# A change to a kernel

A Trainium2 kernel in Tile. Each change is traced through the code before it is run; then its result is given, and at the end why.

## The inputs

From the reference program:

~~~python
D_MODEL = 1024
BATCH = 1
SEQ = 512
DEPTH = 1
CHUNK = 64
HEAD_DIM = 64
N_HEADS_A = 8
N_HEADS_B = 8
WIDTH_A = N_HEADS_A * HEAD_DIM
WIDTH_B = N_HEADS_B * HEAD_DIM
LEFT_CHUNKS = 8
BAND = (LEFT_CHUNKS + 1) * CHUNK
MAX_REL = 128
N_REL = 2 * MAX_REL + 1
SB_BLOCK = 128
N_EXPERTS = 16
N_GROUPS = 4
EXPERTS_PER_GROUP = N_EXPERTS // N_GROUPS
TOP_K = 2
D_EXPERT = 512
ALPHA = (2 * DEPTH) ** 0.25
BETA_INIT = (8 * DEPTH) ** -0.25
LN_EPS = 1e-5
SPLIT_A = 3 * WIDTH_A
SPLIT_B = SPLIT_A + 3 * WIDTH_B
PROJ_COLS = SPLIT_B + 2 * D_MODEL
kernel_name = "hybrid_chunked_relpos_stickbreaking_grouped_moe_deepnorm"
_drawn_inputs = setup_inputs
def setup_inputs(seed: int = 0) -> dict:
    key = jax.random.key(seed)
    ks = jax.random.split(key, 16)
    f32 = jnp.float32
    col_scale = np.ones((PROJ_COLS,), np.float32)
    col_scale[2 * WIDTH_A:3 * WIDTH_A] = BETA_INIT
    col_scale[SPLIT_A + 2 * WIDTH_B:SPLIT_B] = BETA_INIT
    x = jax.random.normal(ks[0], (BATCH, SEQ, D_MODEL), f32)
    w_in = jax.random.normal(ks[1], (DEPTH, D_MODEL, PROJ_COLS), f32) * D_MODEL ** -0.5 * jnp.asarray(col_scale)
    rel_bias = jax.random.normal(ks[2], (DEPTH, N_HEADS_A, N_REL), f32) * 0.1
    w_up_a = jax.random.normal(ks[3], (DEPTH, WIDTH_A, D_MODEL), f32) * WIDTH_A ** -0.5 * BETA_INIT
    w_up_b = jax.random.normal(ks[4], (DEPTH, WIDTH_B, D_MODEL), f32) * WIDTH_B ** -0.5 * BETA_INIT
    w_out = jax.random.normal(ks[5], (DEPTH, D_MODEL, D_MODEL), f32) * D_MODEL ** -0.5 * BETA_INIT
    ln1_g = 1.0 + 0.02 * jax.random.normal(ks[6], (DEPTH, D_MODEL), f32)
    ln1_b = 0.02 * jax.random.normal(ks[7], (DEPTH, D_MODEL), f32)
    w_router = jax.random.normal(ks[8], (D_MODEL, N_EXPERTS), f32) * D_MODEL ** -0.5
    b_router = 0.01 * jax.random.normal(ks[9], (N_EXPERTS,), f32)
    w_gate = jax.random.normal(ks[10], (DEPTH, N_EXPERTS, D_MODEL, D_EXPERT), f32) * D_MODEL ** -0.5 * BETA_INIT
    w_up = jax.random.normal(ks[11], (DEPTH, N_EXPERTS, D_MODEL, D_EXPERT), f32) * D_MODEL ** -0.5 * BETA_INIT
    w_down = jax.random.normal(ks[12], (DEPTH, N_EXPERTS, D_EXPERT, D_MODEL), f32) * D_EXPERT ** -0.5 * BETA_INIT
    ln2_g = 1.0 + 0.02 * jax.random.normal(ks[13], (DEPTH, D_MODEL), f32)
    ln2_b = 0.02 * jax.random.normal(ks[14], (DEPTH, D_MODEL), f32)
    return {"x": x, "w_in": w_in, "rel_bias": rel_bias, "w_up_a": w_up_a, "w_up_b": w_up_b,
            "w_out": w_out, "ln1_g": ln1_g, "ln1_b": ln1_b, "w_router": w_router,
            "b_router": b_router, "w_gate": w_gate, "w_up": w_up, "w_down": w_down,
            "ln2_g": ln2_g, "ln2_b": ln2_b}
def setup_inputs(seed=0):
    import zlib
    import numpy as np
    out = dict(_drawn_inputs(seed))
    spreads = {}
    factors = {'rel_bias': 8.0, 'w_up_a': 4.006, 'b_router': 16.346, 'ln2_g': 7.529, 'ln2_b': 7.885}
    for name, (base, spread) in spreads.items():
        noise = np.random.default_rng([zlib.crc32(name.encode()), seed]).standard_normal(out[name].shape)
        drawn = base * np.exp(spread * noise) if base else spread * noise
        out[name] = __import__('jax').numpy.asarray(drawn.astype(out[name].dtype))
    for name, factor in factors.items():
        out[name] = (out[name] * factor).astype(out[name].dtype)
    return out
~~~

## The kernel

This version passes the check below. Parts that the changes do not touch are left out, as marked.

~~~python
from contextlib import ExitStack
import concourse.bass as bass
import concourse.tile as tile
from concourse import mybir
from concourse._compat import with_exitstack
F32 = mybir.dt.float32
F32R = mybir.dt.float32r
BF = mybir.dt.bfloat16
I32 = mybir.dt.int32
AF = mybir.ActivationFunctionType
OP = mybir.AluOpType
AX = mybir.AxisListType
P = 128
S = 512
D = 1024
KT = D // P
NT = S // P
HD = 64
NE = 16
DE = 512
CAP = 128
ALPHA = 2.0 ** 0.25
EPS = 1e-5
SCALE = HD ** -0.5
NEG = -1.0e30
BIG = 16384
TINY = 2.0 ** -126
NG = 8
NRAW = 24
GB = 1
NRAW3 = 11
AHEAD = 4
LOADC = 2, 0
KEEPX = 6
SPX = 1
GATHERS = ((2, 3), (3, 5)), (), ((2, 3),), ((2, 3),)
RAW1 = 2
EARLY = 2
RING = 4
NXG = 2
LASTP = 180
WARM = 8
# ... lines 43 to 46 left out
def kernel_body(ctx: ExitStack, tc: tile.TileContext, xT, x, wq, wv, relr, wupa, wupb, wout,
                      ln1g, ln1b, wrt, brt, gbc, wg, wu, wd, ln2g, ln2b, out):
    nc = tc.nc
    PSUM = bass.MemoryType.PSUM
    def sb(name, bufs=1, side="left"):
        return tc.tile_pool(name=name, bufs=bufs, side=side, reuse_waits="tile")
    def ps(name):
        return tc.tile_pool(name=name, bufs=1, space=PSUM, reuse_waits="tile")
    const = ctx.enter_context(sb("const"))
    ring = ctx.enter_context(sb("ring"))
    dram = ctx.enter_context(tc.tile_pool(name="dram", bufs=1, space=bass.MemoryType.DRAM))
    ctx.enter_context(nc.allow_non_contiguous_dma(reason="row layouts"))
    x1d = dram.tile([S, D], F32, name="x1d")
    x1k = dram.tile([S, D], F32, name="x1k")
    jp = const.tile([P, P], I32, name="jp")
    nc.gpsimd.iota(jp, pattern=[[1, P]], base=0, channel_multiplier=-1)
    ident = const.tile([P, P], F32, name="ident")
    nc.vector.tensor_scalar(ident, jp, 0.0, None, op0=OP.is_equal)
    identb = const.tile([P, P], BF, name="identb")
    nc.vector.tensor_scalar(identb, jp, 0.0, None, op0=OP.is_equal)
    sbmask = const.tile([P, P], BF, name="sbmask")
    nc.vector.tensor_scalar(sbmask, jp, 0.0, NEG, op0=OP.is_ge, op1=OP.mult)
    tri = const.tile([P, P], BF, name="tri")
    nc.vector.tensor_scalar(tri, jp, 0.0, None, op0=OP.is_gt)
    mhalf = const.tile([P, 1], F32, name="mhalf")
    nc.gpsimd.memset(mhalf, -0.5)
    ones = const.tile([P, P], BF, name="ones")
    nc.gpsimd.memset(ones, 1.0)
    onesf = const.tile([P, P], F32, name="onesf")
    nc.gpsimd.memset(onesf, 1.0)
    slots = const.tile([P, P], F32, name="slots")
    nc.gpsimd.iota(slots, pattern=[[1, P]], base=1, channel_multiplier=0,
                   allow_small_or_imprecise_dtypes=True)
    off4 = const.tile([P, NT], F32, name="off4")
    nc.gpsimd.iota(off4, pattern=[[-P, NT]], base=1, channel_multiplier=0,
                   allow_small_or_imprecise_dtypes=True)
    c4 = const.tile([P, 4], F32, name="c4")
    nc.gpsimd.iota(c4, pattern=[[-1, 4]], base=4, channel_multiplier=0, allow_small_or_imprecise_dtypes=True)
    tie = const.tile([P, 4, 4], F32, name="tie")
    nc.gpsimd.iota(tie, pattern=[[-1, 4], [1, 4]], base=0, channel_multiplier=0, allow_small_or_imprecise_dtypes=True)
    nc.vector.tensor_scalar(tie, tie, 0.0, -TINY, op0=OP.is_lt, op1=OP.mult)
    tokf = const.tile([P, NT, NE], F32, name="tokf")
    nc.gpsimd.iota(tokf, pattern=[[P, NT], [0, NE]], base=BIG, channel_multiplier=1,
                   allow_small_or_imprecise_dtypes=True)
    part = const.tile([P, 1], BF, name="part")
    nc.gpsimd.iota(part, pattern=[[0, 1]], base=0, channel_multiplier=1, allow_small_or_imprecise_dtypes=True)
    aux = const.tile([P, NT], BF, name="aux")
    nc.gpsimd.iota(aux, pattern=[[P, NT]], base=-BIG, channel_multiplier=0,
                   allow_small_or_imprecise_dtypes=True)
    ordered, pe_order = [False], [False]
    def ko(ins):
        pe = pe_order[0] and ins.ins.engine == mybir.EngineType.PE
        return tc.keep_in_program_order(ins) if ordered[0] or pe else ins
    def split_hi(raw, eng="a"):
        hi = ring.tile([P, 1024], F32R, name="whi", bufs=RING)
        lo = ring.tile([P, 1024], F32R, name="wlo", bufs=RING)
        if eng == "a":
            ko(nc.scalar.activation(hi, raw, AF.Copy))
        else:
            ko(nc.vector.tensor_copy(hi, raw))
        return raw, hi, lo
    def split_lo(raw, hi, lo, eng="v"):
        e = nc.vector if eng == "v" else nc.gpsimd
        ko(e.tensor_tensor(lo, raw, hi.bitcast(F32), op=OP.subtract))
        return hi, lo
    def split(raw, eng="a", leng="v"):
        return split_lo(*split_hi(raw, eng), leng)
    def split_w(src):
        raw = raw1.tile([P, 1024], F32, name="raw", bufs=RAW1)
        nc.sync.dma_start(raw, src)
        return split(raw)
    def busy(o, n):
        for _ in range(n):
            ko(nc.tensor.matmul(o.rearrange("p (k f) -> p k f", k=4), ones, ones[:, None, :].to_broadcast([P, 4, P]),
                                start=True, stop=True))
    def mm3(o, ahi, alo, bhi, blo, start, stop):
        ko(nc.tensor.matmul(o, ahi, bhi, start=start, stop=False))
        ko(nc.tensor.matmul(o, ahi, blo, start=False, stop=False))
        ko(nc.tensor.matmul(o, alo, bhi, start=False, stop=stop))
    e_r1 = ExitStack()
    raw1 = e_r1.enter_context(sb("raw1", side="right"))
    e_o = ExitStack()
    opool = e_o.enter_context(sb("o", side="right"))
    e_x = ExitStack()
    xpool = e_x.enter_context(sb("xt", side="right"))
    e_g = ExitStack()
    gpool = e_g.enter_context(sb("gates", side="right"))
    e_at = ExitStack()
    at = e_at.enter_context(sb("at", side="right"))
    aps = e_at.enter_context(ps("aps"))
    xhi = xpool.tile([P, KT, S], F32R, name="xhi")
    xlo = xpool.tile([P, KT, S], F32R, name="xlo")
    VT = []
    OH = [opool.tile([P, 4, S], F32R, name=f"ohi{b}") for b in range(2)]
    OL = [opool.tile([P, 4, S], F32R, name=f"olo{b}") for b in range(2)]
    def load_x(c, first):
        raw = at.tile([P, 1024], F32, name="xr", bufs=2)
        if c == 0:
            w = raw1.tile([P, 1024], F32, name="raw", bufs=RAW1)
            hi = ring.tile([P, 1024], F32R, name="whi", bufs=RING)
            lo = ring.tile([P, 1024], F32R, name="wlo", bufs=RING)
            parts = [slice(0, 512), slice(512, 1024)]
        else:
            parts = [slice(0, 1024)]
        for k, cs in enumerate(parts):
            n = 2 // len(parts)
            nc.sync.dma_start(raw[:, cs].rearrange("p (k t) -> p k t", k=n),
                              xT[(2 * c + k) * P:(2 * c + k + n) * P].rearrange("(k p) t -> p k t", p=P))
            if c == 0:
                nc.scalar.dma_start(w[:, cs], first[:, cs])
        for k in range(2):
            cs = slice(k * 512, (k + 1) * 512)
            nc.scalar.activation(xhi[:, 2 * c + k], raw[:, cs], AF.Copy)
            nc.vector.tensor_tensor(xlo[:, 2 * c + k], raw[:, cs], xhi[:, 2 * c + k].bitcast(F32), op=OP.subtract)
            if c == 0:
                nc.scalar.activation(hi[:, cs], w[:, cs], AF.Copy)
                nc.vector.tensor_tensor(lo[:, cs], w[:, cs], hi[:, cs].bitcast(F32), op=OP.subtract)
        return (hi, lo) if c == 0 else None
    def values(b):
        VT.append(at.tile([P, NT, 512], F32, name=f"v{b}"))
        acc = [aps.tile([P, 512], F32, name="s" if i < 2 else "tp", bufs=2) for i in range(NT)]
        for c in range(4):
            w = load_x(c, wv[b, c]) if b == 0 else None
            hi, lo = w or split_w(wv[b, c])
            for k in range(2):
                for i in range(NT):
                    kt = 2 * c + k
                    ts = slice(i * P, (i + 1) * P)
                    mm3(acc[i], xhi[:, kt, ts], xlo[:, kt, ts], hi[:, k * 512:(k + 1) * 512],
                        lo[:, k * 512:(k + 1) * 512], kt == 0, kt == KT - 1)
        for i in range(NT):
            nc.scalar.activation(VT[b][:, i], acc[i], AF.Copy)
    def project(col, done, psum=None):
        st = {}
        def step(kt):
            if kt == 0:
                st["w"] = split_w(wq[col])
                st["o"] = psum() if psum else aps.tile([P, S], F32, name="pj", bufs=3)
            hi, lo = st["w"]
            cs = slice(kt * P, (kt + 1) * P)
            mm3(st["o"], hi[:, cs], lo[:, cs], xhi[:, kt], xlo[:, kt], kt == 0, kt == KT - 1)
            if kt == KT - 1:
                done(st["o"])
        return [lambda kt=kt: step(kt) for kt in range(KT)]
    def qk_proj(b, pr):
        heads = [[], []]
        sgn = -SCALE if b == 0 else SCALE
        def q_done(pq):
            for h in range(2):
                hs = slice(h * HD, (h + 1) * HD)
                q = at.tile([P, S], F32R, name="q", bufs=4)
                nc.scalar.activation(q[0:HD], pq[hs], AF.Copy, scale=sgn)
                nc.vector.scalar_tensor_tensor(q[HD:P], pq[hs], sgn, q[0:HD].bitcast(F32),
                                               op0=OP.mult, op1=OP.subtract)
                heads[h].append(q)
        def k_done(pk):
            for h in range(2):
                hs = slice(h * HD, (h + 1) * HD)
                k1 = at.tile([P, S], F32R, name="k1", bufs=4)
                k2 = at.tile([P, S], F32R, name="k2", bufs=4)
                for z in range(2):
                    nc.scalar.activation(k1[z * HD:(z + 1) * HD], pk[hs], AF.Copy)
                for z in range(2):
                    nc.vector.tensor_tensor(k2[z * HD:(z + 1) * HD], pk[hs], k1[0:HD].bitcast(F32),
                                            op=OP.subtract)
                heads[h] += [k1, k2]
        return project(12 * b + pr, q_done), project(12 * b + 4 + pr, k_done), heads
    def scores(hd, i, mask):
        q, k1, k2 = hd
        n = (i + 1) * P
        nn = max(n, 256)
        s = aps.tile([P, S], F32, name="s", bufs=2)
        qs = q[:, i * P:(i + 1) * P]
        ko(nc.tensor.matmul(s[:, :nn], qs, k1[:, :nn], start=True, stop=False))
        ko(nc.tensor.matmul(s[:, :nn], qs, k2[:, :nn], start=False, stop=not mask))
        if mask:
            ko(nc.tensor.matmul(s[:, n - P:n], identb, sbmask, start=False, stop=True))
        return s
    class Head:
        def __init__(self, b, pr, h, hd):
            self.b, self.h, self.head, self.hd = b, h, 2 * pr + h, hd
            self.p, self.off = [], 0
        def S(self, i):
            (self.softmax if self.b == 0 else self.sticks)(i)
        def softmax(self, i):
            if i == 0:
                self.tb = at.tile([P, S], F32, name="bt", bufs=2)
                nc.sync.dma_start(self.tb, relr[self.head])
                nc.gpsimd.tensor_scalar(self.tb, self.tb, -1.0, 1.0, op0=OP.mult, op1=OP.mult)
                nc.gpsimd.memset(self.tb[0:HD, S - HD:S], -NEG)
                self.st = at.tile([P, 3, NT], F32, name="st", bufs=2)
            st = self.st
            n = (i + 1) * P
            s = scores(self.hd, i, False)
            l = at.tile([P, S], F32, name="l", bufs=2)
            nc.vector.tensor_tensor_reduce(l[:, :n], s[:, :n], self.tb[:, S - n:], scale=1.0, scalar=-NEG,
                                           op0=OP.add, op1=OP.min, accum_out=st[:, 0, i:i + 1])
            p = at.tile([P, S], F32, name="p", bufs=6)
            nc.scalar.activation(p[:, :n], l[:, :n], AF.Exp, bias=st[:, 0, i:i + 1], scale=-1.0,
                                 accum_out=st[:, 1, i:i + 1])
            nc.vector.reciprocal(st[:, 2, i:i + 1], st[:, 1, i:i + 1])
            nc.gpsimd.tensor_scalar(p[:, :n], p[:, :n], st[:, 2, i:i + 1], 1.0, op0=OP.mult, op1=OP.mult)
            self.p.append(p)
        def sticks(self, i):
            n = (i + 1) * P
            s = scores(self.hd, i, True)
            kp = at.tile([P, S], F32, name="l", bufs=2)
            nc.scalar.activation(kp[:, :n], s[:, :n], AF.Sigmoid, scale=-1.0)
            bt = at.tile([P, S], F32, name="bt", bufs=2)
            nc.scalar.activation(bt[:, :n], s[:, :n], AF.Sigmoid)
            g = at.tile([P, S], F32, name="g", bufs=2)
            nc.vector.tensor_tensor_scan(g[:, :n][:, ::-1], kp[:, :n][:, ::-1], kp[:, :n][:, ::-1],
                                         1.0, op0=OP.mult, op1=OP.bypass)
            p = at.tile([P, S], F32, name="p", bufs=6)
            nc.gpsimd.tensor_tensor(p[:, :n - 1], bt[:, :n - 1], g[:, 1:n], op=OP.mult)
            nc.gpsimd.memset(p[:, n - 1:n], 0.0)
            self.p.append(p)
        def T(self, u):
            if u == 0:
                self.pT = at.tile([P, 1280], F32, name="pT", bufs=2)
            tp = aps.tile([P, S], F32, name="tp", bufs=2)
            n = S - u * P
            for k, (i, j) in enumerate([(i, u) for i in range(u, NT)] + [(3, 3)] * (u == 2)):
                ko(nc.tensor.transpose(tp[:, k * P:(k + 1) * P], self.p[i][:, j * P:(j + 1) * P], ident))
            n += P * (u == 2)
            o = self.pT[:, self.off:self.off + n]
            if (u + self.h) % 2:
                nc.scalar.activation(o, tp[:, :n], AF.Copy)
            else:
                nc.vector.tensor_copy(o, tp[:, :n])
            self.off += n
    logits = []
    def gate(c, b, g, psum=None):
        def done(pg):
            if phase[0]:
                nc.scalar.activation(g, pg, AF.Sigmoid)
            else:
                nc.scalar.activation(g, pg, AF.Copy)
                logits.append(g)
        return project(24 + 8 * b + c, done, psum)
    early, queue, phase = {}, [], [0]
    for n in range(NG):
        c, b = divmod(n, 2)
        early[c, b] = gpool.tile([P, S], F32, name=f"ge{n}")
        queue += gate(c, b, early[c, b])
    def run(steps, n=KT):
        for f in steps[:n]:
            f()
        del steps[:n]
    pe_order[0] = True
    pairs = [(b, pr) for b in range(2) for pr in range(4)]
    busy(aps.tile([P, S], F32, name="pv", bufs=1), WARM)
    values(0)
    Q, K, heads = qk_proj(*pairs[0])
    run(Q)
    run(K)
    values(1)
    heads_ = []
    def products(pi):
        b, pr = pairs[pi]
        pv = aps.tile([P, S], F32, name="pv", bufs=1)
        off = 0
        for j in range(NT):
            n = S - j * P
            for h in range(2):
                H = heads_[2 * pi + h]
                hs = slice(h * HD, (h + 1) * HD)
                cs = slice(H.head * HD, (H.head + 1) * HD)
                ko(nc.tensor.matmul(pv[hs, j * P:], VT[b][:, j, cs], H.pT[:, off:off + n],
                                    start=j == 0, stop=j == NT - 1))
            off += n
        nc.scalar.activation(OH[b][:, pr], pv, AF.Copy)
        nc.vector.tensor_tensor(OL[b][:, pr], pv, OH[b][:, pr].bitcast(F32), op=OP.subtract)
    for k in range(2 * len(pairs)):
        b, pr = pairs[k // 2]
        if k == 8:
            phase[0] = 1
            for g in logits:
                nc.scalar.activation(g, g, AF.Sigmoid)
        H = Head(b, pr, k % 2, heads[k % 2])
        if k % 2 == 0:
            nxt = None
            if k // 2 + 1 < len(pairs):
                Q, K, nxt = qk_proj(*pairs[k // 2 + 1])
                F = [Q, K]
            else:
                F = [queue, queue]
        else:
            heads = nxt
        f = F[k % 2]
        heads_.append(H)
        prev = heads_[k - 1] if k else None
        run(queue, 1)
        if k > 2 and k % 2:
            products(k // 2 - 1)
        if prev:
            prev.T(0)
        run(queue, 1)
        H.S(0)
        run(f, 1)
        H.S(1)
        run(f, 1)
        if prev:
            prev.T(1)
        run(f, 1)
        H.S(2)
        run(f, 2)
        H.S(3)
        if prev:
            prev.T(2)
        run(f, 3)
    run(queue, 2)
    H.T(0)
    run(queue, 2)
    H.T(1)
    run(queue, 2)
    H.T(2)
    run(queue, 3)
    products(7)
    run(queue, len(queue))
    pe_order[0] = False
    e_at.close()
    e_m = ExitStack()
    keep = ctx.enter_context(sb("keep"))
    raw3 = ctx.enter_context(sb("raw3"))
    x1p = e_m.enter_context(sb("x1"))
    mp = e_m.enter_context(sb("m"))
    mps = e_m.enter_context(ps("mps"))
    xn = [raw3.tile([P, D], F32, name=f"raw{NRAW + 8 + i}") for i in range(NT)]
    lnw = x1p.tile([P, 2, D], F32, name="lnw")
    nc.scalar.dma_start(lnw[:, 0], ln1g.to_broadcast([P, D]))
    nc.scalar.dma_start(lnw[:, 1], ln1b.to_broadcast([P, D]))
    wr = mp.tile([P, KT, NE], F32, name="wr")
    nc.scalar.dma_start(wr, wrt.rearrange("(k p) e -> p k e", p=P))
    gb = mp.tile([P, 2, KT], F32, name="gb")
    nc.scalar.dma_start(gb, gbc)
    br = mp.tile([1, NE], F32, name="br")
    nc.scalar.dma_start(br, brt)
    wrb = mp.tile([P, KT, NE], F32, name="wrb")
    nc.gpsimd.tensor_tensor(wrb, wr, gb[:, 1, :, None].to_broadcast([P, KT, NE]), op=OP.mult)
    nc.gpsimd.tensor_tensor(wr, wr, gb[:, 0, :, None].to_broadcast([P, KT, NE]), op=OP.mult)
    for i in range(NT):
        nc.scalar.dma_start(xn[i], x[i * P:(i + 1) * P])
    MH, ML = ([raw3.tile([P, KT, P], F32R, name=f"raw{NRAW + 2 * i + n}") for i in range(NT)] for n in range(2))
    rsum = mp.tile([P, 2, NE], F32, name="rsum")
    for k, t in enumerate((wr, wrb)):
        nc.vector.tensor_reduce(rsum[:, k], t.rearrange("p k e -> p e k"), axis=AX.X, op=OP.add)
    nc.vector.tensor_tensor(rsum[0:1, 1], rsum[0:1, 1], br, op=OP.add)
    pgb = mps.tile([P, 2, NE], F32, name="tx")
    nc.tensor.matmul(pgb, onesf, rsum, start=True, stop=True)
    gbw = mp.tile([P, 2, NE], F32, name="gbw")
    nc.vector.tensor_copy(gbw, pgb)
    wo = []
    for c2 in range(KT // 2):
        gates = {}
        for c in (2 * c2, 2 * c2 + 1):
            for b in range(2):
                if (c, b) in early:
                    g = early[c, b]
                else:
                    g = gpool.tile([P, S], F32, name=f"ge{(2 * c + b) % NG}")
                    run(gate(c, b, g, lambda: mps.tile([P, S], F32, name="a", bufs=3)))
                gates[c, b] = g
        for b, wup in enumerate((wupa, wupb)):
            hi, lo = split_w(wup[c2])
            for c in (2 * c2, 2 * c2 + 1):
                g = gates[c, b]
                pu = mps.tile([P, S], F32, name="a", bufs=3)
                for kt in range(4):
                    cs = slice(kt * 256 + (c % 2) * P, kt * 256 + (c % 2) * P + P)
                    mm3(pu, hi[:, cs], lo[:, cs], OH[b][:, kt], OL[b][:, kt], kt == 0, kt == 3)
                nc.vector.tensor_tensor(g, g, pu, op=OP.mult)
        if c2 == 3:
            wo = [split_w(wout[0, c]) for c in range(NWO1)]
        for c in (2 * c2, 2 * c2 + 1):
            m = gates[c, 0]
            nc.vector.tensor_tensor(m, m, gates[c, 1], op=OP.add)
            for i in range(NT):
                ts = slice(i * P, (i + 1) * P)
                nc.scalar.activation(MH[i][:, c], m[:, ts], AF.Copy)
                nc.vector.tensor_tensor(ML[i][:, c], m[:, ts], MH[i][:, c].bitcast(F32), op=OP.subtract)
    e_g.close()
    e_x.close()
    e_o.close()
    e_r1.close()
    rawp = ctx.enter_context(sb("raw2", side="right"))
    for n in [0, 1, 2, 3, 20, 21, 22, 23, 4, 5, 6, 7, 8, 9, 10, 11, 12, 13, 14, 15, 16, 17, 18, 19]:
        rawp.tile([P, 1024], F32, name=f"raw{n}")
    xgb = [keep.tile([P, D], F32, name=f"xg{j}") for j in range(NXG)]
    loaded, nbig = [], [0]
    nwo = 8 - NWO1
    lap1 = [*range(nwo, NRAW), *range(nwo), *(NRAW + n for n in range(8))]
    lap = [nwo, nwo + 1, NRAW + 10, NRAW + 11, *range(nwo + 2, NRAW), *range(nwo), *(NRAW + n for n in range(10))]
    def slot(n):
        if n < nwo:
            return n
        n -= nwo
        return lap1[n] if n < len(lap1) else lap[(n - len(lap1)) % len(lap)]
    def place(n, dt=F32):
        return (rawp if n < NRAW else raw3).tile([P, 1024], dt, name=f"raw{n}")
    def big(dt=F32):
        n = slot(nbig[0])
        nbig[0] += 1
        return place(n, dt)
    def load2(src):
        raw = big()
        nc.sync.dma_start(raw, src)
        return raw
    wo_raw = [load2(wout[c // 4, c % 4]) for c in range(NWO1, 8)]
    wo += [split(r) for r in wo_raw[:4 - NWO1]]
    stream = []
    for e in range(NE + 1):
        gu = [] if e == NE else [src[e, 2 * c * P:(2 * c + 2) * P].rearrange("(k p) f -> p k f", p=P)
                                 for c in range(4) for src in (wg, wu)]
        stream += gu[:AHEAD]
        if e:
            stream += [wd[e - 1, c * P:(c + 1) * P] for c in range(4)]
        stream += gu[AHEAD:]
    def prefetch(hold=False, queue=nc.sync):
        n = len(loaded)
        if n < len(stream):
            raw = xgb[n - 2] if 2 <= n < 4 else big()
            if hold:
                ko(nc.gpsimd.memset(raw[0:1, 0:1], 0.0))
            o = raw if len(stream[n].shape) == 2 else raw.rearrange("p (k f) -> p k f", k=2)
            ko(queue.dma_start(o, stream[n]))
            loaded.append(raw)
    used = []
    def next_w(hi=False, low=None):
        n = len(used)
        k = n % 12
        if hi:
            used.append(n)
            return split_hi(loaded[n])
        pool = n < LASTP and k in ((1, 4, 9) if n >= 12 else (5, 8))
        r = split(loaded[n], "v" if k == 3 and n > 8 else "a", low or ("g" if pool else "v"))
        used.append(n)
        if n >= 4:
            prefetch()
        return r
    po = [mps.tile([P, 512], F32, name="o", bufs=4) for _ in range(NT)]
    for c in range(4):
        hi, lo = wo[c]
        for i in range(NT):
            for k in range(2):
                kt = 2 * c + k
                ts = slice(i * P, (i + 1) * P)
                ws = slice(k * 512, (k + 1) * 512)
                mm3(po[i], MH[i][:, kt], ML[i][:, kt], hi[:, ws], lo[:, ws], kt == 0, kt == KT - 1)
    stt = [mp.tile([P, 2, 6], F32, name=f"lnst{i}") for i in range(NT)]
    def residual(i, hf, po):
        hs = slice(hf * 512, (hf + 1) * 512)
        ko(nc.vector.scalar_tensor_tensor(xn[i][:, hs], xn[i][:, hs], ALPHA, po, op0=OP.mult, op1=OP.add))
        ko(nc.vector.bn_stats(stt[i][:, hf], xn[i][:, hs]))
    for i in range(NT):
        residual(i, 0, po[i])
    wo = [split(r) for r in wo_raw[4 - NWO1:]]
    for _ in range(NRAW + NXG):
        prefetch()
    def small(name, dt=F32):
        return mp.tile([P, NT, NE], dt, name=name)
    lofs = small("lofs")
    lg = keep.tile([P, NT, NE], F32, name="lg")
    mb = keep.tile([P, NT, NE], BF, name="mb")
    pos = keep.tile([P, NT, NE], F32, name="pos")
    vmax = keep.tile([P, NT], F32, name="vmax")
    rs = keep.tile([P, NT], F32, name="rs")
    idx = keep.tile([P, NE], I32, name="idx")
    lp = mps.tile([P, 2, NT, NE], F32, name="tx")
    mvs = []
    def bc(t, n):
        return t[:, :, None].to_broadcast([P, NT, n])
    xts = {}
    def router_t(i, hf):
        tp = mps.tile([P, 512], F32, name="a", bufs=3)
        for k in range(4):
            kt = 4 * hf + k
            ko(nc.tensor.transpose(tp[:, k * P:(k + 1) * P], xn[i][:, kt * P:(kt + 1) * P], ident))
        xt = xts[i, hf] = mp.tile([P, 512], F32, name=f"g{hf}", bufs=GB)
        if hf and i == NT - 1:
            for cs in (slice(0, 256), slice(256, 512)):
                ko(nc.scalar.activation(xt[:, cs], tp[:, cs], AF.Copy))
        else:
            ko(nc.scalar.activation(xt, tp, AF.Copy))
    def router_m(i, hf):
        for k in range(4):
            ko(nc.tensor.matmul(lp[:, hf, i], xts[i, hf][:, k * P:(k + 1) * P], wr[:, 4 * hf + k],
                                start=k == 0, stop=k == 3))
    def norm_stats(i):
        mv = mp.tile([P, 4], F32, name="lnmv", bufs=4)
        mvs.append(mv)
        ko(nc.vector.bn_aggr(mv[:, 0:2], stt[i].rearrange("p a b -> p (a b)")))
        ko(nc.vector.tensor_scalar(mv[:, 1:2], mv[:, 1:2], EPS, None, op0=OP.add))
        ko(nc.gpsimd.tensor_tensor(rs[:, i:i + 1], mv[:, 1:2], mhalf, op=OP.pow))
    def offset_mean(i):
        ko(nc.vector.scalar_tensor_tensor(lofs[:, i], gbw[:, 0], mvs[i][:, 0:1], lp[:, 0, i],
                                          op0=OP.mult, op1=OP.subtract))
    def offsets(i):
        mv = mvs[i]
        ko(nc.vector.tensor_tensor(mv[:, 2:3], mv[:, 1:2], rs[:, i:i + 1], op=OP.mult))
        ko(nc.vector.scalar_tensor_tensor(lofs[:, i], gbw[:, 1], mv[:, 2:3], lofs[:, i],
                                          op0=OP.mult, op1=OP.subtract))
    x1s = xn
    def norm(i):
        mv = mvs[i]
        ko(nc.vector.scalar_tensor_tensor(mv[:, 3:4], mv[:, 0:1], -1.0, rs[:, i:i + 1], op0=OP.mult, op1=OP.mult))
        ko(nc.scalar.activation(xn[i], xn[i], AF.Identity, bias=mv[:, 3:4], scale=rs[:, i:i + 1]))
        for k, op in enumerate((OP.mult, OP.add)):
            for hs in (h0, h1):
                ko(nc.gpsimd.tensor_tensor(xn[i][:, hs], xn[i][:, hs], lnw[:, k, hs], op=op))
    def store(d, i, hs=slice(0, D)):
        ko(nc.sync.dma_start(d[i * P:(i + 1) * P, hs], x1s[i][:, hs]))
    pp = mps.tile([P, NT, NE], F32, name="o", bufs=4)
    def route(i):
        v = lg[:, i].rearrange("p (g e) -> p g e", g=4)
        ko(nc.vector.tensor_tensor_reduce(lg[:, i], lp[:, 1, i], lofs[:, i], scale=1.0, scalar=NEG,
                                          op0=OP.add, op1=OP.max, accum_out=vmax[:, i:i + 1]))
        gm, en, og, d, c, rk = (mp.tile([P] + sh, F32, name=n) for n, sh in (
            ("gm", [4]), ("en", [4]), ("og", [4]), ("d", [4, 4, 4]), ("c", [4, 4, 4]), ("rk", [4, 4])))
        kk = mp.tile([P, 1], F32, name="kk")
        ko(nc.vector.tensor_reduce(gm, v, axis=AX.X, op=OP.max))
        ko(nc.vector.tensor_tensor(d, v[:, :, None, :].to_broadcast([P, 4, 4, 4]),
                                   v[:, :, :, None].to_broadcast([P, 4, 4, 4]), op=OP.subtract))
        ko(nc.vector.scalar_tensor_tensor(en, gm, vmax[:, i:i + 1], c4, op0=OP.is_equal, op1=OP.mult))
        ko(nc.vector.tensor_tensor(c, d, tie[:, None].to_broadcast([P, 4, 4, 4]), op=OP.is_gt))
        ko(nc.vector.tensor_reduce(kk, en, axis=AX.X, op=OP.max))
        ko(nc.vector.tensor_reduce(rk, c, axis=AX.X, op=OP.add))
        ko(nc.vector.tensor_scalar(og, en, kk, None, op0=OP.is_equal))
        ko(nc.vector.scalar_tensor_tensor(mb[:, i].rearrange("p (g e) -> p g e", g=4), rk, 2.0,
                                          og[:, :, None].to_broadcast([P, 4, 4]), op0=OP.is_lt, op1=OP.mult))
    def positions(i):
        ko(nc.tensor.matmul(pp[:, i], tri, mb[:, i], start=True, stop=i == 0))
        for j in range(i):
            ko(nc.tensor.matmul(pp[:, i], ones, mb[:, j], start=False, stop=j == i - 1))
        ko(nc.vector.scalar_tensor_tensor(pos[:, i], pp[:, i], 1.0, mb[:, i], op0=OP.add, op1=OP.mult))
    def slot_onehot(e, oh=None, a=0, b=NT):
        if oh is None:
            oh = (ep if e == 2 else keep).tile([P, NT, P], BF, name="hl" if e == 2 else f"oh{e % 2}")
        ko(nc.vector.tensor_tensor(oh[:, a:b], slots[:, None, :].to_broadcast([P, b - a, P]),
                                   pos[:, a:b, e:e + 1].to_broadcast([P, b - a, P]), op=OP.is_equal))
        return oh
    def onehot_first(a, b):
        ko(nc.vector.tensor_tensor(ohf[:, a:b], slots[:, None, :].to_broadcast([P, b - a, P]),
                                   pos[:, a:b, 0:1].to_broadcast([P, b - a, P]), op=OP.is_equal))
    def slot_rows(e, oh, pi):
        for i in range(NT):
            ko(nc.tensor.matmul(pi, oh[:, i], part, start=i == 0, stop=False))
            ko(nc.tensor.matmul(pi, oh[:, i], aux[:, i:i + 1], start=False, stop=i == NT - 1))
    def slot_tables(a, b, name="th"):
        pi = eps_.tile([P, b - a, 5], F32, name=name)
        for e in range(a, b):
            oh = lateoh.pop(e)
            for i in range(NT):
                ko(nc.tensor.matmul(pi[:, e - a], oh[:, i], wp[:, i, e], start=i == 0, stop=i == NT - 1))
        rows = keep.tile([P, b - a, 1], F32, name="rows")
        ko(nc.vector.tensor_reduce(rows, pi[:, :, 3:5], axis=AX.X, op=OP.add))
        ko(nc.vector.tensor_scalar(idx[:, a:b], rows[:, :, 0], float(BIG), None, op0=OP.add))
        ko(nc.vector.tensor_reduce(wsl[:, a:b], pi[:, :, 0:3], axis=AX.X, op=OP.add))
    lateoh = {}
    p2 = {}
    def out_proj(i, a, b):
        ts = slice(i * P, (i + 1) * P)
        if a == 0:
            p2[i] = mps.tile([P, 512], F32, name="o", bufs=4)
        for kt in range(a, b):
            hi, lo = wo[kt // 2]
            ws = slice((kt % 2) * 512, (kt % 2 + 1) * 512)
            mm3(p2[i], MH[i][:, kt], ML[i][:, kt], hi[:, ws], lo[:, ws], kt == 0, kt == KT - 1)
        if b == KT:
            residual(i, 1, p2[i])
    ordered[0] = True
    pre = []
    h0, h1 = slice(0, 512), slice(512, D)
    for i in range(NT):
        out_proj(i, 0, 2)
        if i == 0:
            router_t(0, 0)
        else:
            router_t(i - 1, 1)
            norm(i - 1)
        out_proj(i, 2, 3)
        if i == 0:
            router_m(0, 0)
            router_t(1, 0)
        else:
            router_m(i - 1, 1)
            offset_mean(i - 1)
            offsets(i - 1)
            route(i - 1)
        out_proj(i, 3, 5)
        if i == 0:
# ... lines 638 to 654 left out
        if i == 2:
            ohf = mp.tile([P, NT, P], F32, name="g0", bufs=GB)
# ... lines 657 to 663 left out
    xps = [mps.tile([P, 512], F32, name="o", bufs=4) for _ in range(2)]
    picks = [(i, kt) for i in range(NT) for kt in range(KT)]
    def pick(n):
        for _ in range(n):
            i, kt = picks.pop(0)
            ko(nc.tensor.matmul(xps[kt // 4][:, kt % 4 * P:(kt % 4 + 1) * P], xn[i][:, kt * P:(kt + 1) * P], ohf[:, i],
                                start=i == 0 and kt % 4 == 0, stop=i == NT - 1 and kt % 4 == 3))
    pick(4)
    router_t(3, 1)
# ... lines 673 to 681 left out
    pr = keep.tile([P, NT, NE], F32, name="pr")
# ... lines 683 to 691 left out
    wet = keep.tile([P, NE, NT], F32, name="wet")
    wp = keep.tile([P, NT, NE, 5], BF, name="wp")
    nc.gpsimd.tensor_copy(wp[:, :, :, 3], part[:, None, :].to_broadcast([P, NT, NE]))
    nc.gpsimd.tensor_copy(wp[:, :, :, 4], bc(aux, NE))
    wsl = keep.tile([P, NE], F32, name="wsl")
    sm = keep.tile([P, NT, 1], F32, name="sm")
# ... lines 698 to 712 left out
    def token_weights(n):
        for _ in range(n):
            next(todo)
    pc = mps.tile([P, NE], F32, name="a", bufs=3)
    for i in range(NT):
        ko(nc.tensor.matmul(pc, ones, mb[:, i], start=i == 0, stop=i == NT - 1))
    cm = keep.tile([P, 1], F32, name="cm")
    pick(15)
    moves = []
    def move(e, kind, ins):
        for e2, kind2, ins2 in moves:
            if kind2 != kind and e2 // 4 != e // 4:
                tc.declare_no_dep(ins.ins, ins2.ins, reason="rows of different groups")
        moves.append((e, kind, ins))
    def gather(e):
        move(e, "in", ko(nc.gpsimd.indirect_dma_start(
            out=xgb[e % NXG], out_offset=None, in_=x1d,
            in_offset=bass.IndirectOffsetOnAxis(ap=idx[:, e:e + 1], axis=0),
            bounds_check=S - 1, oob_is_err=False)))
# ... lines 732 to 735 left out
    def split_first(hf, part):
        gh, gl = xgt[0, hf]
        t3_ = xps[hf].rearrange("p (k t) -> p k t", k=4)
        if part == 0:
            ko(nc.scalar.activation(gh, t3_, AF.Copy))
        else:
            ko(nc.vector.tensor_tensor(gl, t3_, gh.bitcast(F32), op=OP.subtract))
# ... lines 743 to 762 left out
    def transpose_x(e, hf):
        xg = xgb[e % NXG]
        tp = xtp[e, hf] = eps_.tile([P, 512], F32, name="tx")
        for k in range(4):
            kt = 4 * hf + k
            ko(nc.tensor.transpose(tp[:, k * P:(k + 1) * P], xg[:, kt * P:(kt + 1) * P], ident))
    def split_x(e, hf):
        gh, gl = xgt[e, hf] = [ep.tile([P, 4, P], F32R, name=f"{n}{hf}") for n in ("gh", "gl")]
        t3_ = xtp.pop((e, hf)).rearrange("p (k t) -> p k t", k=4)
        ko(nc.scalar.activation(gh, t3_, AF.Copy))
        ko(nc.vector.tensor_tensor(gl, t3_, gh.bitcast(F32), op=OP.subtract))
    def weights():
        return pre.pop(0)[-2:]
    def ahead(**kw):
        if len(used) < len(stream) and len(pre) < RING - 1:
            pre.append(next_w(**kw))
    yhl = []
    def split_y(py, hf, part):
        ws = slice(hf * 512, (hf + 1) * 512)
        if part == 0:
            ko(nc.scalar.activation(yhl[0][:, ws], py[hf], AF.Copy))
            return
        ko(nc.vector.tensor_tensor(yhl[1][:, ws], py[hf], yhl[0][:, ws].bitcast(F32), op=OP.subtract))
    def down(e, hh, hl):
        py = [eps_.tile([P, 512], F32, name=f"py{j}") for j in range(2)]
        def mm(c, hf, hi, lo):
            ws = slice(hf * 512, (hf + 1) * 512)
            mm3(py[hf], hh[:, c], hl[:, c], hi[:, ws], lo[:, ws], c == 0, c == 3)
# ... lines 791 to 807 left out
        for c in range(4):
            if e + 2 < NE and c in (0, 2):
                transpose_x(e + 2, c // 2)
                if c == 0:
# ... lines 812 to 816 left out
        y = ep.tile([P, D], F32, name="y")
# ... lines 818 to 822 left out
    def general(most):
        names = [slot(nbig[0] + n) for n in range(6)]
        nbig[0] += 6
        def at_(n, shape=None, dt=F32):
            t = place(names[n], dt)
            return t if shape is None else t[:, :shape[0] * shape[1]].rearrange("p (k t) -> p k t", k=shape[0])
        with tc.If(most > CAP):
# ... lines 830 to 834 left out
            oid = dram.tile([P, NE, NT], I32, name="oid")
            nc.gpsimd.dma_start(oid, oi)
            wed = dram.tile([P, NE, NT], F32, name="wed")
            nc.gpsimd.dma_start(wed, wet)
            with tc.For_i(0, NE, 1) as ei:
                oe = ep.tile([P, 1, NT], I32, name="oe")
                nc.gpsimd.dma_start(oe, oid[:, bass.ds(ei, 1)])
                we = ep.tile([P, 1, NT], F32, name="we")
                nc.gpsimd.dma_start(we, wed[:, bass.ds(ei, 1)])
                for i in range(NT):
# ... lines 845 to 847 left out
                    for hf in range(2):
                        tp = eps_.tile([P, 512], F32, name="tx")
# ... lines 850 to 853 left out
                    gu = [eps_.tile([P, DE], F32, name=f"py{j}") for j in range(2)]
# ... lines 855 to 865 left out
                    tp = eps_.tile([P, 512], F32, name="tx")
# ... lines 867 to 871 left out
                    for hf in range(2):
                        yp = eps_.tile([P, 512], F32, name="th")
# ... lines 874 to 887 left out
    def hidden_last():
        hh = ep.tile([P, 4, P], F32R, name="hh")
        hl = ep.tile([P, 4, P], F32R, name="hl")
        tps = []
        for z in range(2):
# ... lines 893 to 895 left out
            tps.append(eps_.tile([P, 2, P], F32, name=("th", "tx")[z]))
# ... lines 897 to 904 left out
    def hidden_t(h):
        tp = eps_.tile([P, 512], F32, name="th")
        for k in range(4):
            ko(nc.tensor.transpose(tp[:, k * P:(k + 1) * P], h[:, k * P:(k + 1) * P], ident))
        hh = ep.tile([P, 4, P], F32R, name="hh")
        hl = ep.tile([P, 4, P], F32R, name="hl")
        t3_ = tp.rearrange("p (k t) -> p k t", k=4)
        ko(nc.scalar.activation(hh, t3_, AF.Copy))
        ko(nc.vector.tensor_tensor(hl, t3_, hh.bitcast(F32), op=OP.subtract))
        return hh, hl
    lnw2, base = [], []
    def final_select():
        sel = big(F32R)[:, :S]
        gid = ep.tile([P, NT + 1], F32, name="gid")
        ko(nc.vector.tensor_copy(gid[:, NT:], idx[:, NE - 1:]))
        ko(nc.vector.tensor_scalar(gid[:, :NT], off4, gid[:, NT:], None, op0=OP.add))
        for i in range(NT):
            ko(nc.vector.tensor_scalar(sel[:, i * P:(i + 1) * P], slots, gid[:, i:i + 1], None, op0=OP.is_equal))
        return sel
    def final_loads():
        for i in range(NT):
            base.append(big())
            nc.sync.dma_start(base[i], x1d[i * P:(i + 1) * P])
        lnw2.extend(big() for _ in range(2))
    for e in range(NE):
        pgu = [eps_.tile([P, DE], F32, name=n, bufs=2) for n in ("pg", "pu")]
        for c in range(8):
            if c == SPX and e:
                split_x(e, 1)
            if c == 2 and e:
                hid = hidden_t(h)
            if e == 0 and c in (5, 7):
                transpose_x(1, c // 2 - 2)
                if c == 5:
                    split_x(1, 0)
            if c == AHEAD and e:
                down(e - 1, *hid)
            late = e + 4 < NE
            if e == 0 and c == 2:
                lateoh[0] = slot_onehot(0)
                lateoh[2] = slot_onehot(2)
            if e == 0 and c == 4:
                lateoh[1] = oh1
                slot_tables(0, 3)
                gather(2)
                lateoh[3] = slot_onehot(3)
            if e == 0 and c == 6:
                slot_tables(3, 4)
            if c == 6 and late and e:
                slot_tables(e + 4 if e > 1 else 4, e + 5)
            hi, lo = weights()
# ... lines 956 to 960 left out
            if e == 0 and c == 0:
                pi = eps_.tile([P, 1], F32, name="th")
# ... lines 963 to 966 left out
            if e == 0 and c == KEEPX:
                ci = keep.tile([P, 1], I32, name="ci")
# ... lines 969 to 973 left out
            if c == (6 if last else 7):
                h = ep.tile([P, DE], F32, name="hh")
                ko(nc.scalar.activation(h, pgu[0], AF.Silu))
            if c == 7 and not last:
                ko(nc.vector.scalar_tensor_tensor(h, pgu[1], wsl[:, e:e + 1], h, op0=OP.mult, op1=OP.mult))
            ahead(hi=last and c > 5)
            if (e, c) == LOADC:
                most = nc.values_load(ci[0:1, 0:1], min_val=0, max_val=S)
            if e == NE - 1 and c == 1:
                sel = final_select()
            if c == (3 if e else 7) and late:
                lateoh[e + 4] = slot_onehot(e + 4)
            for n in GATHERS[e % 4] if e else ((3, 7),):
                if c == n[1] and e + n[0] < NE:
                    gather(e + n[0])
            if last and c == 5:
                ordered[0] = False
                general(most)
                ordered[0] = True
                final_loads()
    busy(eps_.tile([P, 512], F32, name="py1"), WARM3)
    hid = hidden_last()
    busy(eps_.tile([P, 512], F32, name="py1"), WARM4)
    py = down(NE - 1, *hid)
    pf, xos = {}, []
    mvs = [ep.tile([P, 8], F32, name="mv", bufs=4) for _ in range(NT)]
    sqs = [big() for _ in range(2)]
    def combine(i, hf):
        ws = slice(hf * 512, (hf + 1) * 512)
        if hf == 0:
            pf[i, hf] = eps_.tile([P, 512], F32, name=("pg", "pu")[i % 2], bufs=2)
        else:
            pf[i, hf] = eps_.tile([P, 512], F32, name=("th", "tx", "py0", "py1")[i])
        for n in range(2):
            ko(nc.tensor.matmul(pf[i, hf], sel[:, i * P:(i + 1) * P], yhl[n][:, ws], start=n == 0, stop=n == 1))
    def norm_add(i, hf):
        ws = slice(hf * 512, (hf + 1) * 512)
        mv = mvs[i]
        ko(nc.vector.tensor_tensor_reduce(base[i][:, ws], pf[i, hf], base[i][:, ws], scale=1.0, scalar=0.0,
                                          op0=OP.add, op1=OP.add, accum_out=mv[:, hf:hf + 1]))
        if hf == 0:
            ko(nc.gpsimd.tensor_scalar(mv[:, 5:6], mv[:, 0:1], -2.0 / D, 1.0, op0=OP.mult, op1=OP.mult))
    def norm_mean(i):
        mv = mvs[i]
        ko(nc.gpsimd.tensor_scalar(mv[:, 2:3], mv[:, 0:1], mv[:, 1:2], -1.0 / D, op0=OP.add, op1=OP.mult))
    def norm_square(i, hf):
        mv = mvs[i]
        ws = slice(hf * 512, (hf + 1) * 512)
        ko(nc.scalar.activation(sqs[i % 2][:, ws], base[i][:, ws], AF.Square, bias=mv[:, 5:6],
                                accum_out=mv[:, 3 + hf:4 + hf]))
        if hf == 1:
            ko(nc.scalar.activation(mv[:, 6:7], mv[:, 5:6], AF.Square, bias=mv[:, 2:3], scale=-1.0))
    def norm_gain(i):
        xos.append(big())
        ko(nc.vector.scalar_tensor_tensor(xos[i], base[i], mvs[i][:, 2:3], lnw2[0], op0=OP.add, op1=OP.mult))
    def norm_dev(i):
        mv = mvs[i]
        ko(nc.gpsimd.tensor_scalar(mv[:, 3:4], mv[:, 3:4], mv[:, 4:5], 1.0 / D, op0=OP.add, op1=OP.mult))
        ko(nc.gpsimd.tensor_scalar(mv[:, 3:4], mv[:, 3:4], mv[:, 6:7], EPS / ALPHA ** 2, op0=OP.subtract, op1=OP.add))
        ko(nc.gpsimd.tensor_tensor(mv[:, 7:8], mv[:, 3:4], mhalf, op=OP.pow))
    def norm_out(i, hf, eng):
        xo = xos[i]
        ws = slice(hf * 512, (hf + 1) * 512)
        rstd = mvs[i][:, 7:8]
        if eng == "g":
            ko(nc.scalar.activation(xo[:, ws], xo[:, ws], AF.Copy, scale=rstd))
            ko(nc.gpsimd.tensor_tensor(xo[:, ws], xo[:, ws], lnw2[1][:, ws], op=OP.add))
        else:
            ko(nc.vector.scalar_tensor_tensor(xo[:, ws], xo[:, ws], rstd, lnw2[1][:, ws], op0=OP.mult, op1=OP.add))
        ko((nc.scalar if i == 1 else nc.sync).dma_start(out[i * P:(i + 1) * P, ws], xo[:, ws]))
# ... lines 1044 to 1087 left out
def kernel(x, w_in, rel_bias, w_up_a, w_up_b, w_out, ln1_g, ln1_b, w_router, b_router,
# ... lines 1089 to 1100 left out
    def up(a):
        return c(a[0].reshape(4, P, 4, 256).transpose(2, 1, 0, 3)).reshape(4, P, 1024)
# ... lines 1103 to 1112 left out
    for name, a in host.items():
        arrays[f"in_{name}_dram"] = a
        args.append(nc.dram_tensor(f"in_{name}_dram", a.shape, mybir.dt.from_np(a.dtype),
                                   kind="ExternalInput").ap())
    args.append(nc.dram_tensor("out_0_dram", (S, D), F32, kind="ExternalOutput").ap())
# ... lines 1118 to 1122 left out
~~~

## The check

Each version is built for the chip and then run in the instruction-level simulator with its race detector on. The run must end, and the outputs must be finite and agree with the reference within bounds. A version can fail by a data race, a semaphore race, a deadlock, NaN or inf, wrong values, a read of memory that it has not written, or a refusal by the build. The simulator fills memory that was never written with NaN and refuses most reads of bytes that still belong to an earlier tile. Tile gives a tile its slot at its first write; tiles of one tag take their slots in the order in which the code first writes them, while other ready work may be reordered; a deadlock over slots is found when the kernel is built.

## Change 1, to the kernel above

~~~diff
--- before.py
+++ after.py
@@ -263,7 +263,7 @@
             self.p.append(p)
         def T(self, u):
             if u == 0:
-                self.pT = at.tile([P, 1280], F32, name="pT", bufs=2)
+                self.pT = at.tile([P, 1280], F32, name="pT", bufs=3)
             tp = aps.tile([P, S], F32, name="tp", bufs=2)
             n = S - u * P
             for k, (i, j) in enumerate([(i, u) for i in range(u, NT)] + [(3, 3)] * (u == 2)):
@@ -337,8 +337,8 @@
         heads_.append(H)
         prev = heads_[k - 1] if k else None
         run(queue, 1)
-        if k > 2 and k % 2:
-            products(k // 2 - 1)
+        if k > 2 and k % 2 == 0:
+            products(k // 2 - 2)
         if prev:
             prev.T(0)
         run(queue, 1)
@@ -356,6 +356,7 @@
             prev.T(2)
         run(f, 3)
     run(queue, 2)
+    products(6)
     H.T(0)
     run(queue, 2)
     H.T(1)
@@ -478,8 +479,7 @@
         if hi:
             used.append(n)
             return split_hi(loaded[n])
-        pool = n < LASTP and k in ((1, 4, 9) if n >= 12 else (5, 8))
-        r = split(loaded[n], "v" if k == 3 and n > 8 else "a", low or ("g" if pool else "v"))
+        r = split(loaded[n], "a", low or "v")
         used.append(n)
         if n >= 4:
             prefetch()
~~~

### Trace

1. The diff by hunk.
- `pT` in `T` goes from `bufs=2` to `bufs=3`: one more `[P, 1280]` F32 slot in pool `at`.
- In the head loop, `products(k // 2 - 1)` at odd k > 2 becomes `products(k // 2 - 2)` at even k > 2. It touches `pv`, `VT`, `pT`, `OH`, `OL`.
- `products(6)` is added before the last `H.T(0)`.
- In `next_w`, `pool` is dropped; hi always goes to ScalarE, and lo to VectorE unless `low` is given. Tags `whi`, `wlo` are the same.

2. Which products run? Even k = 4, 6, 8, 10, 12, 14 give 0 to 5; the tail gives 6 and then 7. All eight pairs appear once, so every `OH[b][:, pr]` and `OL[b][:, pr]` is written.

3. Are the transposes complete before use? Head 0 is transposed at k=1, head 1 at k=2, head 2 at k=3. At k=4 `products(0)` reads heads 0 and 1, both with `off` at 1280. At k=8 `products(2)` reads heads 4 and 5, transposed at k=5 and k=6. At k=14 `products(5)` reads heads 10 and 11. `products(6)` needs 12 and 13, from k=13 and k=14. `products(7)` follows head 15's `H.T(2)`. The data is there.

4. Can the `pT` slots deadlock? First writes: head 0 slot 0, head 1 slot 1, head 2 slot 2, head 3 slot 0 again. Head 3's `prev.T(0)` at k=4 stands after `products(0)`, the last reader of slots 0 and 1. At the middle, head 7 writes at k=8 after `products(2)` released heads 4 and 5; head 6 holds the third slot. At the end head 15 follows `products(6)`, with only head 14 live. Three slots suffice in PE program order.

5. Does `pv` or another PSUM tag change? `pv` stays one bank; `s` 2, `tp` 2, `pj` 3 and `pv` 1 make 8 banks. Each `pv` is read by ScalarE and VectorE before the next product, with Tile's dependency. The two heads' matmuls write partitions 0-63 and 64-127, separate quadrants, so one `start` does not clear the other's bits under the Trainium skill's PSUM rule.

6. Does the extra slot fit? The pools open together are added per partition in bytes, small tiles padded to 32.
- `const`: jp, ident, onesf, slots 2048; identb, sbmask, tri, ones 1024; tokf 256; tie 64; mhalf, off4, c4, part, aux 160. Sum 3552.
- `ring`: `whi` and `wlo`, 4 slots each of 4096: 32768.
- `raw1`: 2 x 4096 = 8192.
- `opool`: four tiles of 4 x 512 x 4 = 8192: 32768.
- `xpool`: two of 16384: 32768.
- `gpool`: 8 x 2048 = 16384.
Subtotal 126432.

7. Pool `at`: `xr` 8192; `v0`, `v1` 16384; `q`, `k1`, `k2` 24576; `bt` 4096; `st` 48 padded to 64, twice, 128; `l` 4096; `p` 6 x 2048 = 12288; `g` 4096. That is 73856 without `pT`. With two `pT` it is 84096, with three 89216.

8. Totals: before, 126432 + 84096 = 210528. After, 215648. The Trainium skill's SBUF page gives 224 KiB active less 16 KiB of descriptor scratch, about 208 KiB, which is 212992 bytes. Before, 2464 bytes were free; the new slot needs 5120, so the sum is 2656 over.

9. Could something not be live at that time? `e_at.close()` comes only after the last `products(7)`, and `e_g`, `e_x`, `e_o`, `e_r1` close later still; `const` and `ring` live to the end. `xr` sits in `at` under its own tag, so its 8192 bytes are not shared with `pT`. Left and right sides share the same partition bytes. Dropping all padding saves well under 200 bytes, not 2656. The overflow stands.

10. `next_w`: `nc.scalar.activation` writes F32R hi and `nc.vector.tensor_tensor` writes lo, both SBUF and already used in this form. `split_hi` still returns the triple for `hi=True`. `used` and `prefetch()` keep their order, so slots of `loaded` are released by the same reads, now on other engines with Tile's waits. Values remain raw minus hi. `weight_steps` is partly left out, but it sees the same tuples.

11. Weighing: order, slots and values of the moved products hold, and the weight split is only an engine choice. The one certain fault is the SBUF sum in the attention phase, met while the pools are laid out, before any simulation. The forecast is a refusal for lack of space; the remaining doubt is the exact usable limit.

Verdict before the run: the build refuses it (chance of passing: 6 in 100).

### Result

The version was refused by the build.

~~~text
ValueError: Not enough space for pool "at" with 87.125 kb per partition, max_allocated=0 in MemoryType.SB. There was 84.375 kb per partition left
  Pool allocated at kernel.py:135
  line 1119, in kernel: kernel_body(tc, *args)
~~~

## Trying a fix

Steps 7 to 9 found it: the third `pT` makes `at` 89216 bytes, the message's 87.125 kb. The 84.375 kb left is 86400, so 2816 must go. `xr` holds 8192 for `values(0)` only, before any `pT`; sharing that tag supplies them.

~~~diff
--- before.py
+++ after.py
@@ -141,5 +141,5 @@
     OL = [opool.tile([P, 4, S], F32R, name=f"olo{b}") for b in range(2)]
     def load_x(c, first):
-        raw = at.tile([P, 1024], F32, name="xr", bufs=2)
+        raw = at.tile([P, 1280], F32, name="pT", bufs=3)
         if c == 0:
             w = raw1.tile([P, 1024], F32, name="raw", bufs=RAW1)
~~~

Without `xr`, `at` needs 81024 bytes, 79.125 kb, below 84.375 kb. Four input loads take the three `pT` slots first; their readers finish without any head's work, so `Head.T` can reuse them. Each access slices columns 0 to 1023, all written. The moved products free two slots before the next head needs one. A hidden ordering fault in the moved products or the weight splits remains the smaller risk. Chance of passing: 86 in 100.

The patched version passed the check.

The run confirms that `at` now fits and that the moved products and the engine choice in `next_w` pass together; neither hunk was tested alone, and the patched version was not run on a chip. The patch cures the fault and keeps the whole change. It gives up only the separate slots of `xr`: early `pT` writes now wait for the last reads of input loads. Another place is `bufs=1` for `xr`: it saves 4096 bytes, more than the 2816 that must go, but each input load would then wait for the last read of the one before. It was not run.

## Why change 1 failed

The rule comes from the message: a pool must fit in the space left per partition. Every tag without `offset=` adds its full slots to that sum, even if its tiles are used only at the start, as `xr` is. With `bufs=2` for `pT` the pool needed 84096 bytes and had 2304 to spare. That margin is what protected the passing kernel, and one more slot of 5120 bytes exceeds it.

On a chip. The build refuses this version, so no program exists and nothing reaches a chip.

The trace in hindsight. The forecast was right, by the right cause. Steps 6 and 7 carry it, with step 7's sum for `at` exact.

Step 8 is false in "2464 bytes were free" and "2656 over": by the message the values are 2304 and 2816. Step 9 repeats it in "not 2656". The trace's own sums leave 86560 bytes for `at`, 160 more than the message; the printed lines do not settle that difference.

The result settles step 11's doubt about the usable limit as far as `at` is concerned. That the moved products and the `next_w` split hold is supported by the patched version, which keeps both and passed. Step 10's "`weight_steps` is partly left out" is unsupported: no printed line has that name, so what it says of the tuples there cannot be checked.

To carry over. When a change raises `bufs`, or adds or widens a tile, add up every pool open at that moment in bytes per partition and compare the growth with the space left, here 5120 against 2304.
